# A change to a kernel

A Trainium2 kernel in raw Bass. Each change is traced through the code before it is run; then its result is given, and at the end why.

## The inputs

From the reference program:

~~~python
D_MODEL = 1024
BATCH = 1
SEQ = 256
DEPTH = 2
GRID_W = 64
CTX_LEN = 256
N_MOD = 9
D_FF = 2816
RMS_EPS = 1e-6
NEG_INF = -1e30
ROPE_THETA = 10000.0
N_MIX_GROUPS = 4
GROUP_W = D_MODEL // N_MIX_GROUPS
MIX_W = N_MIX_GROUPS * GROUP_W
MLA_HEADS = 4
MLA_NOPE = 64
MLA_ROPE = 32
MLA_V = GROUP_W // MLA_HEADS
MLA_Q_LORA = 256
MLA_KV_LORA = 128
MLA_QBLK = 128
NAT_HEADS = 4
NAT_HD = GROUP_W // NAT_HEADS
NAT_KR = 8
NAT_KC = 16
GDN_HEADS = 4
GDN_DK = 64
GDN_DV = GROUP_W // GDN_HEADS
GDN_CHUNK = 64
SSM_HEADS = 4
SSM_P = GROUP_W // SSM_HEADS
SSM_GROUPS = 2
SSM_STATE = 128
SSM_CHUNK = 128
CONV_K = 5
MLA_COLS = MLA_Q_LORA + MLA_KV_LORA + MLA_ROPE
NAT_COLS = 3 * GROUP_W
GDN_QK = GDN_HEADS * GDN_DK
GDN_QKV = 2 * GDN_QK + GDN_HEADS * GDN_DV
GDN_COLS = GDN_QKV + GROUP_W + 4 * GDN_HEADS
SSM_XBC = GROUP_W + 2 * SSM_GROUPS * SSM_STATE
SSM_COLS = GROUP_W + SSM_XBC + 2 * SSM_HEADS
IN_COLS = MLA_COLS + NAT_COLS + GDN_COLS + SSM_COLS
~~~

The reference program's inputs, by name, type and shape:

~~~text
x: float32 [1, 256, 1024]
c: float32 [1, 1024]
ctx: float32 [1, 256, 1024]
c_ctx: float32 [1024]
w_mod: float32 [2, 1024, 9216]
b_mod: float32 [2, 9216]
norm_g: float32 [2, 6, 1024]
ffn1_w1: float32 [2, 1024, 2816]
ffn1_w3: float32 [2, 1024, 2816]
ffn1_w2: float32 [2, 2816, 1024]
ffn2_w1: float32 [2, 1024, 2816]
ffn2_w3: float32 [2, 1024, 2816]
ffn2_w2: float32 [2, 2816, 1024]
w_in: float32 [2, 1024, 3256]
w_out: float32 [2, 1024, 1024]
mla_gq: float32 [2, 256]
mla_gkv: float32 [2, 128]
mla_wuq: float32 [2, 256, 384]
mla_wukv: float32 [2, 128, 512]
mla_gout: float32 [2, 256]
nat_rpb: float32 [2, 4, 15, 31]
nat_gout: float32 [2, 256]
gdn_conv_w: float32 [2, 5, 768]
gdn_a_log: float32 [2, 2, 4]
gdn_dt_bias: float32 [2, 2, 4]
gdn_gnorm: float32 [2, 64]
ssm_conv_w: float32 [2, 5, 768]
ssm_conv_b: float32 [2, 768]
ssm_a_log: float32 [2, 2, 4]
ssm_dt_bias: float32 [2, 2, 4]
ssm_d: float32 [2, 4]
ssm_gnorm: float32 [2, 256]
~~~

## The kernel

This version passes the check below. Parts that the changes do not touch are left out, as marked.

~~~python
from contextlib import ExitStack
import numpy as np
# ... lines 3 to 14 stand in the diff
C_IDENT, C_ONES, C_TRI, C_NEG, C_HALF, C_NATM = 0, 128, 256, 512, 768, 896
C_COS, C_SIN, C_ROT, C_SEL, C_LEV = 960, 1216, 1472, 1504, 1506
# ... lines 17 to 29 left out
    first = np.clip(q - window // 2, 0, grid_w - window)
# ... lines 31 to 53 left out
def trunk(nc, out, consts, x, c, ctx, c_ctx, w_mod, b_mod, norm_g, ffn1_w1, ffn1_w3, ffn1_w2,
# ... lines 55 to 57 left out
    LAYERS, D, _ = w_in.shape
    KC = D // P
    FF = ffn1_w1.shape[2]
    FB = FF // P
    LAT, CTX = x.shape[1], ctx.shape[1]
    T = LAT + CTX
    HALF = CTX
    assert LAT == CTX == 256 and D == 1024 and FF == 2816
    NMOD = w_mod.shape[2] // D
    NH = 4
# ... lines 68 to 96 stand in the diff
        gpre = sb("gpre", [P, 3, KC, 2])
        gpost = sb("gpost", [P, 3, KC, 2])
        scT = sb("scT", [P, KC, 2])
        epsc = sb("epsc", [P, 2])
# ... lines 101 to 103 left out
        small = sb("small", [P, 64])
        mlaw = sb("mlaw", [P, 2 * 384 + 512])
        ps = [es.enter_context(nc.psum_tensor(f"bank{b}", [P, 512], F32)) for b in range(8)]
        sems = {}
        def sem(name):
            if name not in sems:
                sems[name] = es.enter_context(nc.semaphore(name))
            return sems[name]
        ident = cst[:, C_IDENT:C_IDENT + P]
# ... lines 113 to 118 left out
        def view(at, *shape, parts=slice(0, P)):
            n = int(np.prod(shape))
            v = arena[parts, at:at + n]
            if len(shape) == 1:
                return v
# ... lines 124 to 135 stand in the diff
        dtr = view(8256, NT, 8)
        cT = view(8288, 3, T)
        krT = view(9824, T)
        nqkT = view(10336, 4, T)
        natv = view(12384, NT, 256)
        cin = view(13408, 12, 2, 260)
        ATT = 13408
# ... lines 143 to 150 left out
        natb = view(ATT + 9216, 2, NH, 256)
# ... lines 152 to 181 left out
        uTf = uT[:, :, :].rearrange("p k t -> p (k t)")
        PARAM_DMAS = 7 + LAYERS * 17
        def rows(w):
            return w.rearrange("(k p) n -> p k n", p=P)
        weights_landed = [sem(f"weights_landed{s}") for s in range(RING)]
# ... lines 187 to 198 stand in the diff
                count[0] += 1
                eng.drain().then_inc(met, 1)
                eng.wait_ge(met, 4 * count[0])
            return meet
        def linked(eng, s):
            count = [0]
            def link(ins):
                count[0] += 1
                ins.then_inc(s, 1)
# ... lines 208 to 213 stand in the diff
        x_ready, x_squared, x_scaled = sem("x_ready"), sem("x_squared"), sem("x_scaled")
# ... lines 215 to 243 stand in the diff
        def tile_of(d, n):
            return n if d == 0 else B_TILE[n]
        def att_units(l):
            tiles = range(NT) if l < LAYERS - 1 else (2, 3)
# ... lines 248 to 255 stand in the diff
            return [2 * h + i for h in hs for i in range(2)]
        SUBS = ((0, False), (1, True), (2, True))
        block = es.enter_context(nc.Block())
        @block.sync
# ... lines 260 to 299 stand in the diff
                sp.dma_start(xin[:, t, :], src).then_inc(params_in, 16)
            sp.dma_start(crow[0:8, :], c_ctx.rearrange("(k p) -> k p", p=P)).then_inc(params_in, 16)
            sp.dma_start(crow[8:16, :], c[0].rearrange("(k p) -> k p", p=P)).then_inc(params_in, 16)
            dmas = 7
            for l in range(LAYERS):
# ... lines 305 to 317 left out
                for at, gp, sp_ in ((0, gdn_dt_bias, ssm_dt_bias), (16, gdn_a_log, ssm_a_log)):
                    for kind, par in enumerate((gp, sp_)):
                        dst = gpar[:, l, at:at + 16].rearrange("p (d k h) -> p d k h", d=2, k=2)[:, :, kind, :]
                        rows_of.append((dst, par[l].partition_broadcast(P)))
                rows_of.append((gpar[:, l, 32:36], ssm_d[l].partition_broadcast(P)))
                for dst, src in rows_of:
                    sp.dma_start(dst, src).then_inc(params_in, 16)
                dmas += len(rows_of)
# ... lines 326 to 355 stand in the diff
        @block.tensor
        def _(pe):
            meet = meeting(pe)
            def landed(n, turn=0):
                pe.wait_ge(weights_landed[n % RING], 32 * (n // RING + 1) + 32 * turn)
            def setup():
# ... lines 362 to 367 left out
                pe.transpose(ps[1][:, 0:16], crow[0:16, :], ident[0:16, 0:16]).then_inc(setup_t, 1)
                for m in range(KC):
                    if m >= 6:
                        pe.wait_ge(setup_copied, m - 5)
                    for t in range(NT):
                        last = pe.transpose(ps[(2 + m) % 8][:, t * P:(t + 1) * P],
# ... lines 374 to 390 stand in the diff
                        last = pe.matmul(ps[6][:, t:t + 1], src(m)[:, t * P:(t + 1) * P], ones[:, 0:1],
# ... lines 392 to 394 left out
                for t in tiles:
                    last = pe.matmul(ps[5][:, t * P:(t + 1) * P], rst[:, t:t + 1].to_broadcast([P, P]),
                                     ident, start=True, stop=True)
                last.then_inc(rms_spread, 1)
            def prenorm(l, j, hs):
                pe.wait_ge(x_squared, 8 * (3 * l + j + 1))
                norm(6 * l + 2 * j, lambda m: sq[:, m, :], KC, tiles_of(hs))
# ... lines 402 to 440 stand in the diff
                        landed(n0 + j)
                        piece = j
                    pw = IN_PIECES[j][1]
                    wv = ring[:, (n0 + j) % RING, 0:KC * pw].rearrange("p (k n) -> p k n", k=KC)
# ... lines 445 to 457 left out
                    if n + 1 == NU or UNITS[n + 1][1] != j:
                        pe.drain().then_inc(pieces_done, 1)
# ... lines 460 to 699 left out
            def scan_out(l):
                pe.wait_ge(sem("scan_normed"), l + 1)
                for b, src in enumerate((o_tm, o_tm, y_tm, y_tm)):
                    for t in tiles_of(halves(l, True)):
                        last = pe.transpose(ps[b][:, t * P:(t + 1) * P],
                                            src[:, t, (b % 2) * P:(b % 2 + 1) * P], ident)
# ... lines 706 to 721 stand in the diff
            def store():
# ... lines 723 to 757 left out
        def _(act):
# ... lines 759 to 761 left out
            def setup():
# ... lines 763 to 768 left out
                A(scT[:, :, :].rearrange("p k v -> p v k"), ps[1][:, 0:16].rearrange("p (v k) -> p v k", v=2),
                  ACT.Silu).then_inc(setup_copied, 1)
                for m in range(KC):
                    act.wait_ge(setup_t, 3 + m)
# ... lines 773 to 780 stand in the diff
                A(std[:, a:b], ps[6][:, a:b], ACT.Sqrt, bias=epsc[:, 0:1], scale=1.0 / D).then_inc(rms_ready, 1)
            def prenorm(l, j, hs):
                t0 = HALF * hs[0]
                p = 3 * l + j
                for m in range(KC):
                    if p:
# ... lines 787 to 818 stand in the diff
                    bank = ps[n % 4]
                    scale = 1.0
                    if to == "cin":
                        dst, src = cin[:, b, :, 2:258], bank[:, :].rearrange("p (s n) -> p s n", s=2)
                    elif to == "krT":
                        dst, src = krT[64:96, :], bank[64:96, :]
# ... lines 825 to 830 left out
                    A(dst, src, ACT.Copy, scale=scale).then_inc(proj_copied, 1)
# ... lines 832 to 893 left out
            def invert(l):
                for t in range(NT):
# ... lines 896 to 901 left out
                    for s in range(1, N_LEVELS):
                        c0 = w0 * N_LEVELS + 2 * s
                        for d in range(2):
                            act.wait_ge(sem("p1_ready"), c0 + d + 1)
                            A(P1[:, d, :], ps[2 + d][:, :], ACT.Copy).then_inc(sem("p1_copied"), 1)
            def scan(l):
# ... lines 908 to 918 left out
                t0 = HALF * halves(l, True)[0]
                for b in range(4):
# ... lines 921 to 931 stand in the diff
                    A(view(i * 512, 512), ps[i][:, :], ACT.Copy).then_inc(sem("out_copied"), 1)
            setup()
# ... lines 934 to 939 stand in the diff
                prenorm(l, 1, both)
# ... lines 941 to 947 left out
                invert(l)
# ... lines 949 to 956 stand in the diff
            store()
        @block.vector
        def _(dve):
# ... lines 960 to 963 left out
            def wide(a, n):
                return a.unsqueeze(len(a.shape)).to_broadcast([*a.shape, n])
            def heads(a):
                return a.rearrange("p (h n) -> p h n", h=NH)
# ... lines 968 to 979 stand in the diff
                    def part(i):
                        return modT[:, (3 * j + i) * KC:(3 * j + i + 1) * KC, :]
                    g = [wide(prm[:, l, 72 + (2 * j + i) * KC:72 + (2 * j + i + 1) * KC], 2) for i in range(2)]
                    STT(gpre[:, j], part(1), 1.0, g[0], ALU.add, ALU.mult)
                    last = STT(gpost[:, j], part(2), 1.0 if j == 1 else 0.5, g[1], ALU.mult, ALU.mult)
                link(last)
                V.memset(small[:, 58:59], 0.0).then_inc(mod_ready, 1)
            def norm(n, tiles):
                dve.wait_ge(rms_ready, n + 1)
                a, b = tiles[0], tiles[-1] + 1
                V.reciprocal(rst[:, a:b], std[:, a:b]).then_inc(rstd_ready, 1)
                dve.wait_ge(rms_spread, n + 1)
            def prenorm(l, j, hs):
# ... lines 993 to 1008 stand in the diff
                TT(yacc[:, at[1]:T], yacc[:, at[1]:T], ysq[:, at[1]:T], ALU.add).then_inc(y_summed, 1)
            def postnorm(l, j, hs, y):
                t0 = HALF * hs[0]
                q = 3 * l + j
                norm(6 * l + 2 * j + 1, tiles_of(hs))
                for m in range(KC + 1):
                    if m < KC:
                        TT(y(m), y(m), ps[5][:, t0:T], ALU.mult).then_inc(y_scaled, 1)
                    if m:
                        dve.wait_ge(y_scaled, 8 * q + m)
                        for h in hs:
                            o = slice(h * HALF, (h + 1) * HALF)
                            a = h * HALF - t0
                            last = STT(xT[:, m - 1, o], y(m - 1)[:, a:a + HALF], gpost[:, j, m - 1, h:h + 1],
                                       xT[:, m - 1, o], ALU.mult, ALU.add)
# ... lines 1024 to 1044 stand in the diff
                for b in range(12):
                    dve.wait_ge(proj_copied, NU * l + CIN_UNIT[b] + 1)
                    dst = convT[:, b, :].rearrange("p (s n) -> p s n", s=2)
# ... lines 1048 to 1055 left out
            def mla_prep(l):
                dve.wait_ge(sem("c_std"), l + 1)
                V.reciprocal(rst[:, 0:8], std[:, 0:8]).then_inc(sem("c_rstd"), 1)
# ... lines 1059 to 1293 left out
            def add_out(n, ts, out_tm, from_state, within, tmp, egc, done):
# ... lines 1295 to 1307 left out
                last.then_inc(done, 1)
            def out_proj(l, hs):
                t0 = HALF * hs[0]
# ... lines 1311 to 1317 stand in the diff
            neg_a()
# ... lines 1319 to 1324 stand in the diff
                conv(l)
# ... lines 1326 to 1332 left out
                meet()
# ... lines 1334 to 1339 stand in the diff
        def _(pool):
# ... lines 1341 to 1347 left out
            for l in range(LAYERS):
                pool.wait_ge(u_dve, 8 * (3 * l + 2))
                G.memset(cin[:, :, :, 0:2], 0.0)
                G.memset(cin[:, :, :, 258:260], 0.0).then_inc(pads_zero, 1)
# ... lines 1352 to 1414 left out
~~~

## The check

Each version is built for the chip and then run in the instruction-level simulator with its race detector on. The run must end, and the outputs must be finite and agree with the reference within bounds. A version can fail by a data race, a semaphore race, a deadlock, NaN or inf, wrong values, a read of memory that it has not written, or a refusal by the build. The simulator fills memory that was never written with NaN and refuses most reads of bytes that still belong to an earlier tile.

## Change 1, to the kernel above

~~~diff
--- before.py
+++ after.py
@@ -3,12 +3,13 @@
 import concourse.bass as bass
 from concourse import mybir
 F32 = mybir.dt.float32
+F32R = mybir.dt.float32r
 ALU = mybir.AluOpType
 ACT = mybir.ActivationFunctionType
 AX = mybir.AxisListType.X
 P = 128
-RING = 3
-SLOT = 8 * 528
+RING = 4
+SLOT = 8 * 272
 EPS = 1e-6
 NEG = -1e30
 N_LEVELS = 7
@@ -68,29 +69,36 @@
     ROWS, RW = 4, 64
     NT = T // P
     MLA_SCALE, NAT_SCALE, GDN_SCALE = 96 ** -0.5, 64 ** -0.5, 64 ** -0.5
-    MOD_PIECES = NMOD * D // 512
-    UP_PIECES = FF // 256
-    DOWN_PIECES = KC
-    IN_PIECES = [(1184, 512), (1696, 528), (2224, 512), (2736, 520), (0, 416), (416, 512), (928, 256)]
-    OUT_PIECES = 2
+    PARTS = 2
+    HB = FB // PARTS
+    MOD_PIECES = NMOD * D // 256
+    IN_PIECES = [(1184, 256), (1440, 256), (1696, 256), (1952, 272), (2224, 256), (2480, 256), (2736, 256),
+                 (2992, 264), (0, 256), (256, 160), (416, 256), (672, 256), (928, 256)]
+    OUT_PIECES = D // 256
+    FFN_PIECES = [(f"{way}{part}", count) for part in range(PARTS) for way, count in (("up", HB), ("down", KC))]
     stages = []
     for l in range(LAYERS):
-        stages += [("mod", l, MOD_PIECES), ("up0", l, UP_PIECES), ("down0", l, DOWN_PIECES),
-                   ("in", l, len(IN_PIECES)), ("out", l, OUT_PIECES),
-                   ("up1", l, UP_PIECES), ("down1", l, DOWN_PIECES)]
-    FIRST_PIECE, n = {}, 0
-    for name, l, count in stages:
-        FIRST_PIECE[name, l] = n
-        n += count
+        stages += [(("mod", l), MOD_PIECES, False)]
+        stages += [((f"{name}", l, 0), count, True) for name, count in FFN_PIECES]
+        stages += [(("in", l), len(IN_PIECES), False), (("out", l), OUT_PIECES, False)]
+        stages += [((f"{name}", l, 1), count, True) for name, count in FFN_PIECES]
+    FIRST_PIECE, SPLITS_BEFORE, n_split = {}, [], 0
+    for name, count, is_split in stages:
+        FIRST_PIECE[name] = len(SPLITS_BEFORE)
+        for _ in range(count):
+            SPLITS_BEFORE.append(n_split if is_split else None)
+            n_split += is_split
     es = ExitStack()
     with es:
+        ARENA = 29184
         def sb(name, shape):
             return es.enter_context(nc.sbuf_tensor(name, shape, F32))
+        arena_at = -(-nc.sbuf_base // 32) * 32
+        arena = sb("arena", [P, ARENA])
         cst = sb("cst", [P, C_END])
         xT = sb("xT", [P, KC, T])
         uT = sb("uT", [P, KC, T])
         ring = sb("ring", [P, RING, SLOT])
-        arena = sb("arena", [P, 25696])
         prm = sb("prm", [P, LAYERS, 196])
         gpar = sb("gpar", [P, LAYERS, 36])
         modT = sb("modT", [P, NMOD * KC, 2])
@@ -124,12 +132,16 @@
             names = "abcd"[:len(shape)]
             return v.rearrange(f"p ({' '.join(names)}) -> p {' '.join(names)}",
                                **{k: s for k, s in zip(names, shape)})
-        hT = view(0, FB, T)
-        sq = view(FB * T, KC, T)
-        FT = FB * T + KC * T
-        silu_t = view(FT, 2, T)
-        ysq = view(FT + 1024, T)
-        yacc = view(FT + 1536, T)
+        def rounded(name, at, *shape):
+            return nc.alloc_sbuf_tensor_at(name, [P, *shape], F32R, offset=arena_at + 4 * at)
+        uh, ul = rounded("uh", 0, KC, T), rounded("ul", 4096, KC, T)
+        wh, wl = rounded("wh", 8192, 2, 2048), rounded("wl", 12288, 2, 2048)
+        hh, hl = rounded("hh", 16384, HB, T), rounded("hl", 22016, HB, T)
+        sq = view(16384, KC, T)
+        silu_t = view(27648, 2, T)
+        ysq = silu_t[:, 0, :]
+        yacc = view(28672, T)
+        mod_rows = [view(27648 + 256 * b, 256, parts=slice(0, 2)) for b in range(2)]
         convT = view(0, 12, T)
         zgG = view(6144, NT, 272)
         zgS = view(7232, NT, 256)
@@ -187,12 +199,15 @@
         met = sem("met")
         def landed(eng, n0, j, turns=0):
             eng.wait_ge(weights_landed[(n0 + j) % RING], 32 * ((n0 + j) // RING + 1) + 32 * turns)
-        def over_pieces(eng, count, body):
-            with eng.Fori(0, count // RING) as turn:
+        def over_pieces(eng, count, body, peel=0, last=1):
+            turns = (count - last) // RING
+            for p in range(peel * RING):
+                body(p // RING, p % RING, p)
+            with eng.Fori(peel, turns) as turn:
                 for j in range(RING):
-                    body(turn, j)
-            for j in range(count % RING):
-                body(count // RING, j)
+                    body(turn, j, None)
+            for p in range(turns * RING, count):
+                body(turns, p - turns * RING, p)
         def meeting(eng):
             count = [0]
             def meet():
@@ -208,6 +223,10 @@
                 eng.wait_ge(s, count[0])
             return link
         pieces_done = sem("pieces_done")
+        wh_ready, wl_ready = sem("wh_ready"), sem("wl_ready")
+        uh_ready, ul_ready = sem("uh_ready"), sem("ul_ready")
+        hh_ready, hl_ready = sem("hh_ready"), sem("hl_ready")
+        row_copied, row_turned = sem("row_copied"), sem("row_turned")
         params_in, mla_w_in, nat_bias_in = sem("params_in"), sem("mla_w_in"), sem("nat_bias_in")
         setup_t, setup_copied = sem("setup_t"), sem("setup_copied")
         mod_ready = sem("mod_ready")
@@ -215,29 +234,24 @@
         u_dve, u_act = sem("u_dve"), sem("u_act")
         sums_ready, rms_ready, rstd_ready, rms_spread = (
             sem("sums_ready"), sem("rms_ready"), sem("rstd_ready"), sem("rms_spread"))
-        even_up, silu_done, gated = sem("even_up"), sem("silu_done"), sem("gated")
+        w1_done, silu_done, gated = sem("w1_done"), sem("silu_done"), sem("gated")
         y_mixed, y_copied, y_sq, y_summed, y_scaled = (
             sem("y_mixed"), sem("y_copied"), sem("y_sq"), sem("y_summed"), sem("y_scaled"))
         proj_ready, proj_copied, pads_zero, conv_done, conv_act = (
             sem("proj_ready"), sem("proj_copied"), sem("pads_zero"), sem("conv_done"), sem("conv_act"))
         UNITS = []
-        for b in range(4):
-            UNITS.append(("fm", 0, b * P, P, ("cin", b)))
-        for b in range(2):
-            UNITS.append(("fm", 1, b * P, P, ("cin", 4 + b)))
-        UNITS += [(t, 1, 256, 272, ("zgG", t)) for t in range(NT)]
-        UNITS += [(t, 2, 0, 256, ("zgS", t)) for t in range(NT)]
-        for b in range(2):
-            UNITS.append(("fm", 2, 256 + b * P, P, ("cin", 6 + b)))
-        for b in range(4):
-            UNITS.append(("fm", 3, b * P, P, ("cin", 8 + b)))
-        UNITS += [(t, 3, 512, 8, ("dtr", t)) for t in range(NT)]
-        for b in range(3):
-            UNITS.append(("fm", 4, b * P, P, ("cT", b)))
-        UNITS.append(("fm", 4, 384, 32, ("krT", 0)))
-        for b in range(4):
-            UNITS.append(("fm", 5, b * P, P, ("nqkT", b)))
-        UNITS += [(t, 6, 0, 256, ("natv", t)) for t in range(NT)]
+        for j in range(3):
+            UNITS += [("fm", j, b * P, P, ("cin", 2 * j + b)) for b in range(2)]
+        UNITS += [(t, 3, 0, 272, ("zgG", t)) for t in range(NT)]
+        UNITS += [(t, 4, 0, 256, ("zgS", t)) for t in range(NT)]
+        for j in range(3):
+            UNITS += [("fm", 5 + j, b * P, P, ("cin", 6 + 2 * j + b)) for b in range(2)]
+        UNITS += [(t, 7, 256, 8, ("dtr", t)) for t in range(NT)]
+        UNITS += [("fm", 8, b * P, P, ("cT", b)) for b in range(2)]
+        UNITS += [("fm", 9, 0, P, ("cT", 2)), ("fm", 9, P, 32, ("krT", 0))]
+        for j in range(2):
+            UNITS += [("fm", 10 + j, b * P, P, ("nqkT", 2 * j + b)) for b in range(2)]
+        UNITS += [(t, 12, 0, 256, ("natv", t)) for t in range(NT)]
         NU = len(UNITS)
         CIN_UNIT = {d[1]: n for n, (_, _, _, _, d) in enumerate(UNITS) if d[0] == "cin"}
         B_TILE = (1, 0, 3, 2)
@@ -248,8 +262,10 @@
             return [(mx, t, h) for mx in range(2) for t in tiles for h in range(NH)]
         ATT_BEFORE = [sum(len(att_units(i)) for i in range(l)) for l in range(LAYERS + 1)]
         NLV = N_LEVELS - 1
-        Y_BANKS = (4, 5, 7)
-        Y_CREDIT, GATE_CREDIT = 3, 2
+        Y_BANKS = (4, 7)
+        Y_CREDIT, GATE_CREDIT = 2, 2
+        def y_before(l, j):
+            return (2 * PARTS + 1) * KC * l + (0, PARTS * KC, (PARTS + 1) * KC)[j]
         def halves(l, after):
             return (0, 1) if l < LAYERS - 1 or not after else (1,)
         def tiles_of(hs):
@@ -260,40 +276,46 @@
         def _(sp):
             def piece(n, turn, srcs):
                 if n >= RING:
-                    sp.wait_ge(pieces_done, n - RING + 1 + RING * turn)
+                    before = SPLITS_BEFORE[n - RING]
+                    if before is None:
+                        sp.wait_ge(pieces_done, n - RING + 1 + RING * turn)
+                    else:
+                        sp.wait_ge(wl_ready, before + 1 + RING * turn)
                 for dst, src in srcs:
                     sp.dma_start(dst, src).then_inc(weights_landed[n % RING], 16)
             def cols(n, k, w):
                 return ring[:, n % RING, 0:k * w].rearrange("p (k w) -> p k w", k=k)
             def stage(n0, count, srcs):
+                for j in range(RING):
+                    piece(n0 + j, 0, srcs(j, n0 + j))
                 whole = count // RING
-                if n0 == 0:
-                    for j in range(RING):
-                        piece(j, 0, srcs(j, j))
+                if whole > 1:
                     with sp.Fori(0, whole - 1) as turn:
-                        for j in range(RING):
-                            piece(RING + j, turn, srcs(turn * RING + RING + j, j))
-                else:
-                    with sp.Fori(0, whole) as turn:
-                        for j in range(RING):
+                        for j in range(RING, 2 * RING):
                             piece(n0 + j, turn, srcs(turn * RING + j, n0 + j))
-                for j in range(count % RING):
-                    piece(n0 + whole * RING + j, 0, srcs(whole * RING + j, n0 + whole * RING + j))
+                for j in range(whole * RING, count):
+                    piece(n0 + j, 0, srcs(j, n0 + j))
             def mod_srcs(wm):
                 def srcs(p, n):
-                    dst = cols(n, KC, 512)
-                    return [(dst[:, h:h + 4, :], wm[:, h:h + 4, bass.ds(p * 512, 512)]) for h in (0, 4)]
+                    dst = cols(n, KC, 256)
+                    return [(dst[:, h:h + 4, :], wm[:, h:h + 4, bass.ds(p * 256, 256)]) for h in (0, 4)]
                 return srcs
-            def up_srcs(w1, w3):
+            def up_srcs(w1, w3, part):
                 def srcs(p, n):
-                    dst = ring[:, n % RING, 0:4096].rearrange("p (w k n) -> p w k n", w=2, k=KC)
-                    return [(dst[:, i], w[:, :, bass.ds(p * 256, 256)]) for i, w in enumerate((w1, w3))]
+                    dst = ring[:, n % RING, 0:2048].rearrange("p (w k n) -> p w k n", w=2, k=KC)
+                    return [(dst[:, i], w[:, :, bass.ds(p * P + part * HB * P, P)])
+                            for i, w in enumerate((w1, w3))]
                 return srcs
-            def down_srcs(w2):
+            def down_srcs(w2, part):
                 def srcs(p, n):
-                    dst = cols(n, FB, P)
-                    return [(dst[:, h:h + 11, :], w2[:, h:h + 11, bass.ds(p * P, P)]) for h in (0, 11)]
+                    dst = cols(n, HB, P)
+                    return [(dst[:, a:b, :], w2[:, part * HB + a:part * HB + b, bass.ds(p * P, P)])
+                            for a, b in ((0, 6), (6, HB))]
                 return srcs
+            def ffn(l, f, w1, w3, w2):
+                for part in range(PARTS):
+                    stage(FIRST_PIECE[f"up{part}", l, f], HB, up_srcs(rows(w1[l]), rows(w3[l]), part))
+                    stage(FIRST_PIECE[f"down{part}", l, f], KC, down_srcs(rows(w2[l]), part))
             sp.dma_start(cst[:, :], consts[:, :]).then_inc(params_in, 16)
             for t in range(NT):
                 src = (ctx if t < 2 else x)[0, (t % 2) * P:(t % 2 + 1) * P, :]
@@ -326,30 +348,30 @@
             assert dmas == PARAM_DMAS
             for l in range(LAYERS):
                 stage(FIRST_PIECE["mod", l], MOD_PIECES, mod_srcs(rows(w_mod[l])))
-                stage(FIRST_PIECE["up0", l], UP_PIECES, up_srcs(rows(ffn1_w1[l]), rows(ffn1_w3[l])))
-                stage(FIRST_PIECE["down0", l], DOWN_PIECES, down_srcs(rows(ffn1_w2[l])))
-                sp.dma_start(mlaw[:, 0:768].rearrange("p (k n) -> p k n", k=2), rows(mla_wuq[l])
-                             ).then_inc(mla_w_in, 16)
-                sp.dma_start(mlaw[:, 768:1280], mla_wukv[l]).then_inc(mla_w_in, 16)
-                with nc.allow_non_contiguous_dma(reason="Toeplitz expansion of the window bias"):
-                    for t in range(2):
-                        for rq in range(2):
-                            for h in range(NH):
-                                at = ((l * NH + h) * 15 + 7 - (2 * t + rq)) * 31 + 15 - (RW - 1)
-                                src = bass.AP(nat_rpb.tensor, at, [(1, RW), (31, ROWS), (1, RW)])
-                                dst = natb[rq * RW:(rq + 1) * RW, t, h, :].rearrange("p (r k) -> p r k", r=ROWS)
-                                sp.dma_start(dst, src).then_inc(nat_bias_in, 16)
+                ffn(l, 0, ffn1_w1, ffn1_w3, ffn1_w2)
                 wi, wo = rows(w_in[l]), rows(w_out[l])
                 for j, (c0, w) in enumerate(IN_PIECES):
                     n = FIRST_PIECE["in", l] + j
                     dst = cols(n, KC, w)
                     piece(n, 0, [(dst[:, h:h + 4, :], wi[:, h:h + 4, c0:c0 + w]) for h in (0, 4)])
+                    if j != RING:
+                        continue
+                    sp.dma_start(mlaw[:, 0:768].rearrange("p (k n) -> p k n", k=2), rows(mla_wuq[l])
+                                 ).then_inc(mla_w_in, 16)
+                    sp.dma_start(mlaw[:, 768:1280], mla_wukv[l]).then_inc(mla_w_in, 16)
+                    with nc.allow_non_contiguous_dma(reason="Toeplitz expansion of the window bias"):
+                        for t in range(2):
+                            for rq in range(2):
+                                for h in range(NH):
+                                    at = ((l * NH + h) * 15 + 7 - (2 * t + rq)) * 31 + 15 - (RW - 1)
+                                    src = bass.AP(nat_rpb.tensor, at, [(1, RW), (31, ROWS), (1, RW)])
+                                    dst = natb[rq * RW:(rq + 1) * RW, t, h, :].rearrange("p (r k) -> p r k", r=ROWS)
+                                    sp.dma_start(dst, src).then_inc(nat_bias_in, 16)
                 for j in range(OUT_PIECES):
                     n = FIRST_PIECE["out", l] + j
-                    dst = cols(n, KC, 512)
-                    piece(n, 0, [(dst[:, h:h + 4, :], wo[:, h:h + 4, j * 512:(j + 1) * 512]) for h in (0, 4)])
-                stage(FIRST_PIECE["up1", l], UP_PIECES, up_srcs(rows(ffn2_w1[l]), rows(ffn2_w3[l])))
-                stage(FIRST_PIECE["down1", l], DOWN_PIECES, down_srcs(rows(ffn2_w2[l])))
+                    dst = cols(n, KC, 256)
+                    piece(n, 0, [(dst[:, h:h + 4, :], wo[:, h:h + 4, j * 256:(j + 1) * 256]) for h in (0, 4)])
+                ffn(l, 1, ffn2_w1, ffn2_w3, ffn2_w2)
             sp.wait_ge(sem("out_copied"), 4)
             sp.dma_start(out.rearrange("b (t p) n -> p (b t) n", p=P), view(0, 2, D)).then_inc(sem("stored"), 16)
             sp.wait_ge(sem("stored"), 16)
@@ -374,17 +396,27 @@
                                             xin[:, t, m * P:(m + 1) * P], ident)
                     last.then_inc(setup_t, 1)
             def mod(l):
-                n0 = FIRST_PIECE["mod", l]
-                def body(turn, j):
+                n0, m0 = FIRST_PIECE["mod", l], MOD_PIECES * l
+                def turn_row(turn, j, before):
+                    pe.wait_ge(row_copied, m0 + j + 1 + RING * turn)
+                    for b in range(2):
+                        last = pe.matmul(ps[7][:, bass.ds((turn * RING + j) * 4 + 2 * b, 2)],
+                                         mod_rows[before][:, b * P:(b + 1) * P], ident[0:2, 0:2],
+                                         start=True, stop=True)
+                    last.then_inc(row_turned, 1)
+                def body(turn, j, p):
                     landed(n0 + j, turn)
-                    w = ring[:, (n0 + j) % RING, 0:4096].rearrange("p (k n) -> p k n", k=KC)
-                    for b in range(4):
-                        for k in range(KC):
-                            last = pe.matmul(ps[7][:, bass.ds(turn * (RING * 8) + (j * 4 + b) * 2, 2)],
-                                             w[:, k, b * P:(b + 1) * P], scT[:, k, :],
-                                             start=k == 0, stop=k == KC - 1)
+                    if l or p is None or p >= 2:
+                        pe.wait_ge(row_copied, m0 + j - 1 + RING * turn)
+                    w = ring[:, (n0 + j) % RING, 0:2048].rearrange("p (k n) -> p k n", k=KC)
+                    for k in range(KC):
+                        last = pe.matmul(ps[j % 2][0:2, 0:256], scT[:, k, :], w[:, k, :],
+                                         start=k == 0, stop=k == KC - 1)
                     last.then_inc(pieces_done, 1)
-                over_pieces(pe, MOD_PIECES, body)
+                    if p != 0:
+                        turn_row(turn, j - 1, (j - 1) % 2)
+                over_pieces(pe, MOD_PIECES, body, peel=1, last=0)
+                turn_row(0, MOD_PIECES - 1, 1)
             def norm(n, src, blocks, tiles):
                 for t in tiles:
                     for m in range(blocks):
@@ -402,39 +434,47 @@
             def postnorm(l, j, hs):
                 pe.wait_ge(y_summed, 9 * (3 * l + j + 1))
                 norm(6 * l + 2 * j + 1, lambda m: yacc, 1, tiles_of(hs))
-            def input_ready(l, j, hs):
-                pe.wait_ge(u_dve, 8 * (3 * l + j + 1))
-                if 0 in hs:
-                    pe.wait_ge(u_act, 8 * (3 * l + j + 1))
+            def split_product(bank, w_parts, x_parts, first, last):
+                (w_hi, w_lo), (x_hi, x_lo) = w_parts, x_parts
+                pe.matmul(bank, w_hi, x_hi, start=first, stop=False)
+                pe.matmul(bank, w_hi, x_lo, start=False, stop=False)
+                return pe.matmul(bank, w_lo, x_hi, start=False, stop=last)
             def ffn(l, f, hs):
                 t0 = HALF * hs[0]
-                u, d = FIRST_PIECE[f"up{f}", l], FIRST_PIECE[f"down{f}", l]
-                i, q = 2 * l + f, 3 * l + 2 * f
-                input_ready(l, 2 * f, hs)
-                def up(turn, j):
-                    landed(u + j, turn)
-                    w = ring[:, (u + j) % RING, 0:4096].rearrange("p (w k n) -> p w k n", w=2, k=KC)
-                    for b in range(2):
-                        pe.wait_ge(gated, FB * i + 2 * j + b - 1 + GATE_CREDIT + turn * (2 * RING))
-                        for g in range(2):
+                i = 2 * l + f
+                y0 = y_before(l, 2 * f)
+                for part in range(PARTS):
+                    u, d = FIRST_PIECE[f"up{part}", l, f], FIRST_PIECE[f"down{part}", l, f]
+                    g0 = FB * i + HB * part
+                    def up(turn, j, p):
+                        b = (u + j) % 2
+                        pe.wait_ge(wl_ready, SPLITS_BEFORE[u] + j + 1 + turn * RING)
+                        pe.wait_ge(gated, g0 + j - 1 + GATE_CREDIT + turn * RING)
+                        for g, done in ((0, w1_done), (1, pieces_done)):
                             for k in range(KC):
-                                last = pe.matmul(ps[2 * b + g][:, t0:T], w[:, g, k, b * P:(b + 1) * P],
-                                                 uT[:, k, t0:T], start=k == 0, stop=k == KC - 1)
-                        last.then_inc(even_up if b == 0 else pieces_done, 1)
-                over_pieces(pe, UP_PIECES, up)
-                pe.wait_ge(gated, GATE_CREDIT + FB * (i + 1))
-                def down(turn, j):
-                    landed(d + j, turn)
-                    w = ring[:, (d + j) % RING, 0:FB * P].rearrange("p (k n) -> p k n", k=FB)
-                    pe.wait_ge(y_copied, 8 * q + j + 1 - 3 + Y_CREDIT + turn * RING)
-                    for k in range(FB):
-                        last = pe.matmul(ps[Y_BANKS[j]][:, t0:T], w[:, k, :], hT[:, k, t0:T],
-                                         start=k == 0, stop=k == FB - 1)
-                    last.then_inc(pieces_done, 1)
-                over_pieces(pe, DOWN_PIECES, down)
+                                if part == 0 and j == 0 and g == 0:
+                                    pe.wait_ge(ul_ready, KC * i + k + 1)
+                                ws = slice((g * KC + k) * P, (g * KC + k + 1) * P)
+                                last = split_product(ps[2 * (j % 2) + g][:, t0:T], (wh[:, b, ws], wl[:, b, ws]),
+                                                     (uh[:, k, t0:T], ul[:, k, t0:T]), k == 0, k == KC - 1)
+                            last.then_inc(done, 1)
+                    over_pieces(pe, HB, up)
+                    def down(turn, j, p):
+                        b = (d + j) % 2
+                        pe.wait_ge(wl_ready, SPLITS_BEFORE[d] + j + 1 + turn * RING)
+                        pe.wait_ge(y_copied, y0 + KC * part + j - 1 + Y_CREDIT + turn * RING)
+                        for k in range(HB):
+                            if j == 0:
+                                pe.wait_ge(hl_ready, g0 + k + 1 + GATE_CREDIT)
+                            ws = slice(k * P, (k + 1) * P)
+                            last = split_product(ps[Y_BANKS[j % 2]][:, t0:T], (wh[:, b, ws], wl[:, b, ws]),
+                                                 (hh[:, k, t0:T], hl[:, k, t0:T]), k == 0, k == HB - 1)
+                        last.then_inc(pieces_done, 1)
+                    over_pieces(pe, KC, down)
             def proj(l):
                 n0 = FIRST_PIECE["in", l]
-                input_ready(l, 1, (0, 1))
+                pe.wait_ge(u_dve, 8 * (3 * l + 2))
+                pe.wait_ge(u_act, 8 * (3 * l + 2))
                 piece = None
                 for n, (kind, j, c0, w, _) in enumerate(UNITS):
                     if j != piece:
@@ -706,16 +746,15 @@
                     last.then_inc(sem("scan_feature_major"), 1)
             def out_proj(l, hs):
                 t0 = HALF * hs[0]
-                q = 3 * l + 1
                 for j in range(OUT_PIECES):
                     n = FIRST_PIECE["out", l] + j
                     landed(n)
-                    w = ring[:, n % RING, 0:4096].rearrange("p (k n) -> p k n", k=KC)
-                    for b in range(4):
-                        m = 4 * j + b
-                        pe.wait_ge(y_copied, 8 * q + m + 1 - 3 + Y_CREDIT)
+                    w = ring[:, n % RING, 0:2048].rearrange("p (k n) -> p k n", k=KC)
+                    for b in range(2):
+                        m = 2 * j + b
+                        pe.wait_ge(y_copied, y_before(l, 1) + m - 1 + Y_CREDIT)
                         for k in range(KC):
-                            last = pe.matmul(ps[Y_BANKS[m % 3]][:, t0:T], w[:, k, b * P:(b + 1) * P],
+                            last = pe.matmul(ps[Y_BANKS[m % 2]][:, t0:T], w[:, k, b * P:(b + 1) * P],
                                              uT[:, k, t0:T], start=k == 0, stop=k == KC - 1)
                         last.then_inc(y_mixed, 1)
                     pe.drain().then_inc(pieces_done, 1)
@@ -773,8 +812,18 @@
                     A(xT[:, m, :], ps[(2 + m) % 8][:, :], ACT.Copy).then_inc(setup_copied, 1)
                 for l in range(LAYERS):
                     link(A(gpar[:, l, 16:32], gpar[:, l, 16:32], ACT.Exp))
-                for n in range(Y_CREDIT):
-                    A(small[:, 60 + n:61 + n], epsc[:, 0:1], ACT.Copy).then_inc(y_copied, 1)
+            def mod(l):
+                n0, m0 = FIRST_PIECE["mod", l], MOD_PIECES * l
+                def body(turn, j, p):
+                    act.wait_ge(pieces_done, n0 + j + 1 + turn * RING)
+                    if l or p is None or p >= 2:
+                        act.wait_ge(row_turned, m0 + j - 1 + turn * RING)
+                    A(mod_rows[j % 2], ps[j % 2][0:2, 0:256], ACT.Copy).then_inc(row_copied, 1)
+                over_pieces(act, MOD_PIECES, body, peel=1, last=0)
+            def round_piece(n, turn, floats):
+                act.wait_ge(weights_landed[n % RING], 32 * (n // RING + 1) + 32 * turn)
+                act.wait_ge(pieces_done, n - 1 + RING * turn)
+                A(wh[:, n % 2, 0:floats], ring[:, n % RING, 0:floats], ACT.Copy).then_inc(wh_ready, 1)
             def norm(n, tiles):
                 act.wait_ge(sums_ready, n + 1)
                 a, b = tiles[0], tiles[-1] + 1
@@ -787,32 +836,43 @@
                         act.wait_ge(x_ready, 8 * (p - 1) + m + 1)
                     A(sq[:, m, t0:T], xT[:, m, t0:T], ACT.Square).then_inc(x_squared, 1)
                 norm(6 * l + 2 * j, tiles_of(hs))
-                if 0 in hs:
-                    act.wait_ge(mod_ready, l + 1)
-                    for m in range(KC):
+                act.wait_ge(mod_ready, l + 1)
+                for m in range(KC):
+                    if 0 in hs:
                         act.wait_ge(x_scaled, 8 * p + m + 1)
                         A(uT[:, m, 0:CTX], uT[:, m, 0:CTX], ACT.Identity, scale=gpre[:, j, m, 0:1],
                           bias=modT[:, 3 * j * KC + m, 0:1]).then_inc(u_act, 1)
+                    if j != 1:
+                        act.wait_ge(u_dve, 8 * p + m + 1)
+                        if 0 in hs:
+                            act.wait_ge(u_act, 8 * p + m + 1)
+                        A(uh[:, m, t0:T], uT[:, m, t0:T], ACT.Copy).then_inc(uh_ready, 1)
             def postnorm(l, j, hs):
                 norm(6 * l + 2 * j + 1, tiles_of(hs))
             def ffn(l, f, hs):
                 t0 = HALF * hs[0]
-                u, d = FIRST_PIECE[f"up{f}", l], FIRST_PIECE[f"down{f}", l]
                 i = 2 * l + f
-                def up(turn, j):
-                    for b in range(2):
-                        if b == 0:
-                            act.wait_ge(even_up, UP_PIECES * i + j + 1 + turn * RING)
+                for part in range(PARTS):
+                    u, d = FIRST_PIECE[f"up{part}", l, f], FIRST_PIECE[f"down{part}", l, f]
+                    g0 = FB * i + HB * part
+                    def up(turn, j, p):
+                        if p is None or p < HB - 1:
+                            round_piece(u + j + 1, turn, 2048)
                         else:
-                            act.wait_ge(pieces_done, u + j + 1 + turn * RING)
-                        act.wait_ge(gated, FB * i + 2 * j + b - 1 + GATE_CREDIT + turn * (2 * RING))
-                        A(silu_t[:, b, t0:T], ps[2 * b][:, t0:T], ACT.Silu).then_inc(silu_done, 1)
-                over_pieces(act, UP_PIECES, up)
-                def down(turn, j):
-                    act.wait_ge(pieces_done, d + j + 1 + turn * RING)
-                    A(uTf[:, bass.ds(turn * (RING * T) + j * T + t0, T - t0)], ps[Y_BANKS[j]][:, t0:T],
-                      ACT.Copy).then_inc(y_copied, 1)
-                over_pieces(act, DOWN_PIECES, down)
+                            round_piece(d, 0, HB * P)
+                        act.wait_ge(w1_done, g0 + j + 1 + turn * RING)
+                        act.wait_ge(hl_ready, g0 + j - 1 + GATE_CREDIT + turn * RING)
+                        A(silu_t[:, j % 2, t0:T], ps[2 * (j % 2)][:, t0:T], ACT.Silu).then_inc(silu_done, 1)
+                        act.wait_ge(gated, g0 + j + 1 + GATE_CREDIT + turn * RING)
+                        A(hh[:, bass.ds(turn * RING + j, 1), t0:T], silu_t[:, j % 2, t0:T].unsqueeze(1),
+                          ACT.Copy).then_inc(hh_ready, 1)
+                    over_pieces(act, HB, up)
+                    def down(turn, j, p):
+                        if p is None or p < KC - 1:
+                            round_piece(d + j + 1, turn, HB * P)
+                        elif part + 1 < PARTS:
+                            round_piece(d + j + 1 + turn * RING, 0, 2048)
+                    over_pieces(act, KC, down)
             def proj(l):
                 for n, (kind, j, c0, w, (to, b)) in enumerate(UNITS):
                     act.wait_ge(proj_ready, NU * l + n + 1)
@@ -921,11 +981,6 @@
                     act.wait_ge(sem("scan_feature_major"), 4 * l + b + 1)
                     at = (195, 195, 193, 194)[b]
                     A(uT[:, 4 + b, t0:T], ps[b][:, t0:T], ACT.Copy, scale=prm[:, l, at:at + 1])
-            def out_proj(l, hs):
-                t0 = HALF * hs[0]
-                for m in range(KC):
-                    act.wait_ge(y_mixed, 8 * l + m + 1)
-                    A(view(m * T + t0, T - t0), ps[Y_BANKS[m % 3]][:, t0:T], ACT.Copy).then_inc(y_copied, 1)
             def store():
                 for i in range(4):
                     act.wait_ge(sem("out_turned"), i + 1)
@@ -934,6 +989,8 @@
             meet()
             for l in range(LAYERS):
                 both, hs = halves(l, False), halves(l, True)
+                mod(l)
+                round_piece(FIRST_PIECE["up0", l, 0], 0, 2048)
                 prenorm(l, 0, both)
                 ffn(l, 0, both)
                 postnorm(l, 0, both)
@@ -949,8 +1006,8 @@
                 meet()
                 scan(l)
                 meet()
-                out_proj(l, hs)
                 postnorm(l, 1, hs)
+                round_piece(FIRST_PIECE["up0", l, 1], 0, 2048)
                 prenorm(l, 2, hs)
                 ffn(l, 1, hs)
                 postnorm(l, 2, hs)
@@ -968,12 +1025,20 @@
             def setup():
                 V.memset(epsc[:, :], EPS).then_inc(sem("const_set"), 1)
                 for n in range(GATE_CREDIT):
-                    V.memset(small[:, 56 + n:57 + n], 0.0).then_inc(gated, 1)
+                    V.memset(small[:, 52 + n:53 + n], 0.0).then_inc(gated, 1)
+                    V.memset(small[:, 54 + n:55 + n], 0.0).then_inc(hl_ready, 1)
+                for n in range(Y_CREDIT):
+                    V.memset(small[:, 56 + n:57 + n], 0.0).then_inc(y_copied, 1)
+            def split_rest(n, s, floats):
+                dve.wait_ge(wh_ready, s + 1)
+                at = ring[:, n % RING, 0:floats]
+                TT(wl[:, n % 2, 0:floats], at, wh[:, n % 2, 0:floats].bitcast(F32), ALU.subtract
+                   ).then_inc(wl_ready, 1)
             def neg_a():
                 for l in range(LAYERS):
                     link(TS(gpar[:, l, 16:32], gpar[:, l, 16:32], -1.0, None, ALU.mult))
             def mod(l):
-                dve.wait_ge(pieces_done, FIRST_PIECE["mod", l] + MOD_PIECES)
+                dve.wait_ge(row_turned, MOD_PIECES * (l + 1))
                 pm = ps[7][:, 0:2 * NMOD * KC].rearrange("p (m v) -> p m v", v=2)
                 link(TT(modT[:, :, :], pm, wide(prm[:, l, 0:72], 2), ALU.add))
                 for j in range(3):
@@ -993,16 +1058,22 @@
                 t0 = HALF * hs[0]
                 p = 3 * l + j
                 norm(6 * l + 2 * j, tiles_of(hs))
-                for m in range(KC + 1):
+                i = 2 * l + j // 2
+                for m in range(KC + 2):
                     if m < KC:
                         TT(uT[:, m, t0:T], xT[:, m, t0:T], ps[5][:, t0:T], ALU.mult).then_inc(x_scaled, 1)
-                    if m:
+                    if 1 <= m <= KC:
                         dve.wait_ge(x_scaled, 8 * p + m)
                         b = m - 1
                         TS(uT[:, b, CTX:T], uT[:, b, CTX:T], gpre[:, j, b, 1:2],
                            modT[:, 3 * j * KC + b, 1:2], ALU.mult, ALU.add).then_inc(u_dve, 1)
-            def y_block(q, m, at, more=0):
-                dve.wait_ge(y_copied, 8 * q + m + 1 + Y_CREDIT + more)
+                    if m >= 2 and j != 1:
+                        b = m - 2
+                        dve.wait_ge(uh_ready, KC * i + b + 1)
+                        TT(ul[:, b, t0:T], uT[:, b, t0:T], uh[:, b, t0:T].bitcast(F32), ALU.subtract
+                           ).then_inc(ul_ready, 1)
+            def y_block(q, m, y1, at, more=0):
+                dve.wait_ge(y_copied, y1 + Y_CREDIT + more)
                 dve.wait_ge(y_summed, 9 * q + m + 1 + more)
                 TT(ysq[:, at[1]:T], at[0], at[0], ALU.mult).then_inc(y_sq, 1)
                 dve.wait_ge(y_sq, 8 * q + m + 1 + more)
@@ -1024,21 +1095,42 @@
                         last.then_inc(x_ready, 1)
             def ffn(l, f, hs):
                 t0 = HALF * hs[0]
-                u = FIRST_PIECE[f"up{f}", l]
                 i, q = 2 * l + f, 3 * l + 2 * f
-                hf = view(0, FB * T)
-                def up(turn, j):
-                    for b in range(2):
-                        if b == 1:
-                            dve.wait_ge(pieces_done, u + j + 1 + turn * RING)
-                        dve.wait_ge(silu_done, FB * i + 2 * j + b + 1 + turn * (2 * RING))
-                        TT(hf[:, bass.ds(turn * (2 * RING * T) + (2 * j + b) * T + t0, T - t0)],
-                           silu_t[:, b, t0:T], ps[2 * b + 1][:, t0:T], ALU.mult).then_inc(gated, 1)
-                over_pieces(dve, UP_PIECES, up)
-                V.memset(yacc[:, :], 0.0).then_inc(y_summed, 1)
-                def down(turn, j):
-                    y_block(q, j, (uTf[:, bass.ds(turn * (RING * T) + j * T + t0, T - t0)], t0), turn * RING)
-                over_pieces(dve, DOWN_PIECES, down)
+                y0 = y_before(l, 2 * f)
+                for part in range(PARTS):
+                    u, d = FIRST_PIECE[f"up{part}", l, f], FIRST_PIECE[f"down{part}", l, f]
+                    g0 = FB * i + HB * part
+                    def up(turn, j, p):
+                        if p is None or p < HB - 1:
+                            split_rest(u + j + 1, SPLITS_BEFORE[u] + j + 1 + turn * RING, 2048)
+                        else:
+                            split_rest(d, SPLITS_BEFORE[d], HB * P)
+                        dve.wait_ge(pieces_done, u + j + 1 + turn * RING)
+                        dve.wait_ge(silu_done, g0 + j + 1 + turn * RING)
+                        ht = silu_t[:, j % 2, t0:T]
+                        TT(ht, ht, ps[2 * (j % 2) + 1][:, t0:T], ALU.mult).then_inc(gated, 1)
+                        dve.wait_ge(hh_ready, g0 + j + 1 + turn * RING)
+                        at = bass.ds(turn * RING + j, 1)
+                        TT(hl[:, at, t0:T], ht.unsqueeze(1), hh[:, at, t0:T].bitcast(F32), ALU.subtract
+                           ).then_inc(hl_ready, 1)
+                    over_pieces(dve, HB, up)
+                    if part == PARTS - 1:
+                        V.memset(yacc[:, :], 0.0).then_inc(y_summed, 1)
+                    def down(turn, j, p):
+                        if p is None or p < KC - 1:
+                            split_rest(d + j + 1, SPLITS_BEFORE[d] + j + 1 + turn * RING, HB * P)
+                        elif part + 1 < PARTS:
+                            split_rest(d + KC, SPLITS_BEFORE[d] + KC, 2048)
+                        dve.wait_ge(pieces_done, d + j + 1 + turn * RING)
+                        y = uTf[:, bass.ds(turn * (RING * T) + j * T + t0, T - t0)]
+                        bank = ps[Y_BANKS[j % 2]][:, t0:T]
+                        if part == 0:
+                            V.tensor_copy(y, bank).then_inc(y_copied, 1)
+                        else:
+                            TT(y, y, bank, ALU.add).then_inc(y_copied, 1)
+                        if part == PARTS - 1:
+                            y_block(q, j, y0 + KC * part + j + 1, (y, t0), turn * RING)
+                    over_pieces(dve, KC, down)
                 postnorm(l, 2 * f, hs, lambda m: uT[:, m, t0:T])
             def conv(l):
                 dve.wait_ge(pads_zero, l + 1)
@@ -1311,7 +1403,10 @@
                 q = 3 * l + 1
                 V.memset(yacc[:, :], 0.0).then_inc(y_summed, 1)
                 for m in range(KC):
-                    y_block(q, m, (view(m * T + t0, T - t0), t0))
+                    dve.wait_ge(y_mixed, 8 * l + m + 1)
+                    y = view(m * T + t0, T - t0)
+                    V.tensor_copy(y, ps[Y_BANKS[m % 2]][:, t0:T]).then_inc(y_copied, 1)
+                    y_block(q, m, y_before(l, 1) + m + 1, (y, t0))
                 postnorm(l, 1, hs, lambda m: view(m * T + t0, T - t0))
             setup()
             meet()
@@ -1319,6 +1414,7 @@
             for l in range(LAYERS):
                 both, hs = halves(l, False), halves(l, True)
                 mod(l)
+                split_rest(FIRST_PIECE["up0", l, 0], SPLITS_BEFORE[FIRST_PIECE["up0", l, 0]], 2048)
                 prenorm(l, 0, both)
                 ffn(l, 0, both)
                 prenorm(l, 1, both)
@@ -1334,6 +1430,7 @@
                 scan(l)
                 meet()
                 out_proj(l, hs)
+                split_rest(FIRST_PIECE["up0", l, 1], SPLITS_BEFORE[FIRST_PIECE["up0", l, 1]], 2048)
                 prenorm(l, 2, hs)
                 ffn(l, 1, hs)
         @block.gpsimd
~~~

### Trace

1. Hunks in order.
 - F32R added; `RING` 3→4, `SLOT` 4224→2176 floats.
 - Piece tables rebuilt, `SPLITS_BEFORE` added; arena 29184 floats, allocated first.
 - `rounded` tensors uh/ul/wh/wl/hh/hl laid over the arena; sq, silu_t, ysq, yacc moved, mod_rows added.
 - `over_pieces` gains peel and last; new semaphores; `UNITS` regrouped over 13 pieces; `Y_BANKS` (4,7), credits 2 and 2.
 - sync: ring waits on pieces_done or wl_ready; the natb and mlaw DMAs move behind input piece 4.
 - PE: mod gives 2×256 rows turned into bank 7; FFN uses three-term products.
 - ACT: mod copies, round_piece, uh, hh; out_proj removed.
 - DVE: split_rest, ul, hl, y copies, out_proj copies.

2. Space and overlays. The arena grows by 3488 floats and the ring shrinks by 12672−8704=3968, so the total falls. uh spans 0–4096, ul to 8192, wh to 12288, wl to 16384, hh (11·512) to 22016, hl to 27648, silu_t to 28672, yacc to 29184. This fits exactly. Slots hold at most 8·272=2176 floats.

3. Piece numbering. Per layer 36+38+13+4+38=129. Layer 1 starts at odd piece 129, but `wh[:, n % 2]` and PE's `(u + j) % 2` both use the global number, and a turn adds 4. `landed` gives (n0+j)//4+1+turn, correct for any n0. For 11 pieces `over_pieces` runs turns 0 and 1, then p=8,9,10 with turn 2; for 8, turn 0, then p=4..7; for mod, p=0..3, then turns 1..8.

4. Ring reuse. `stage` with 11 does 0..3, one loop trip for 4..7, then 8..10. A split slot waits `before + 1 + RING * turn` on wl_ready; DVE increments it after reading the slot, itself after wh_ready, so both readers are finished. Other slots wait for pieces_done n−3, meaning piece n−4 is done. Each piece adds 32 to its slot semaphore, and the refill follows the consumer's wait.

5. Split buffers. Can wh be overwritten while PE or DVE reads it? `act.wait_ge(pieces_done, n - 1 + RING * turn)` means piece n−2 is finished, and PE took wl_ready before that piece. DVE's wl write waits `wh_ready, s + 1`, which carries the same order. At the last up, `round_piece(d, 0, HB * P)` needs up 9; at the last down of part 0, both engines process d+8, which is the next u. Indices agree.

6. Mod. PE writes `ps[j % 2][0:2, 0:256]`, waiting row_copied for row p−2 from p=2. ACT waits pieces_done and row_turned for p−2. `turn_row` with j−1=−1 in a loop gives row 4·turn−1, buffer 1, columns from 16·turn−4; the final call uses row 35, columns 140–143, of 144. The product is [2,128]ᵀ by the 2×2 identity, so [128,2]. DVE waits row_turned 36(l+1). In layer 1, banks 0 and 1 were released because PE's down waited every hl_ready; bank 7 because PE's postnorm waited y_summed. mod_rows lies on ysq, which the same y_summed covers before ACT's postnorm ends.

7. Up loop. PE's j waits gated g0+j+1, with two credits: item j−2 is released. Question: part 0 ends at j=10 on pair 0 and part 1 starts on pair 0 too, while the gated wait only covers item 9. Between them, down's `pe.wait_ge(hl_ready, g0 + k + 1 + GATE_CREDIT)` reaches k=10, so item 10 has been gated and subtracted. silu_t slot 0 has the same gap, closed as ACT's w1_done for part 1 follows that PE wait. ACT silu reads the even bank while PE writes the odd one. DVE rereads its in-place `ht` after hh_ready, which ACT raises after gated; the same-engine read is therefore fenced, as the Trainium skill's VectorE page requires. The multiply has one PSUM input.

8. Could engines cycle? ACT at up j wants piece u+j−1 done; PE there needs wl of u+j−1 and gated j−3, both earlier. DVE at j wants wh of u+j+1, issued first by ACT. Down: PE j needs wl d+j (DVE down j−1, before its own wait) and y copy j−2. Part 1 j=0 wants 7 copies, available from part 0. No cycle.

9. Down and sums. `y_before` gives 0, 16, 24 in 40 per layer, matching 16+8+16 copies. `TT(y, y, bank, ALU.add)` in part 1 item m: PE had waited for 7+m copies, at least m+1, so the part 0 write is complete. Banks 4 and 7 alternate and 8 is even. uT being overwritten by y: its readers made uh and ul earlier, and PE waited ul_ready. y_block's counts with `more` of 0 or 4 match y_summed 9q+m+1. In out_proj, DVE waits y_mixed, copies, then waits its own y_copied; PE waits item m−2. The removed ACT copy leaves DVE as the only incrementer of y_copied.

10. Prenorm. uh waits u_dve and, for hs with 0, u_act; i is 2l + j//2 and j=1 makes none, so KC·i counts agree. DVE's lag of two matches. uh covers out_proj's y at 0–4096: ACT's squares first wait all eight x_ready values of the preceding postnorm. For layer 1's last FFN only 256:512 is written and read.

11. Arena neighbours. natb 22624–24672 lies in hl. It is sent after input piece 4, whose slot wait is pieces_done of input piece 0, after PE's last down; sq ends at 20480. cin pads 13408–19648 touch wl, hh and sq: the pool waits u_dve 8(3l+2), after PE's rms_spread. cT, nqkT and natv over wh and wl follow proj_ready. The early round of up0 in the second half comes after the meet. hh over sq: ACT writes after gated, after PE's norm.

12. Projection columns. 1952 with 272 is old 1696+256; dtr at 2992+256=3248 is old 2736+512; krT at 256+128=384. The order and NU=36 are unchanged, and every piece has a unit, so all 13 drains occur.

13. Operand rules. Both matmul operands are F32R and written as F32R by ACT or DVE; the output is a 512-column fp32 bank. The Trainium skill does not say how F32R rounds; hi·hi, hi·lo and lo·hi keep the main residual. The use of `small` 52–57 elsewhere is not printed.

14. Forecast: no fault is met on any printed schedule. The riskiest access is part 1's reuse of bank pair 0 and silu_t slot 0, closed by the hl_ready wait in down. Residual risk lies in the overlay allocation and the rounding. The change should pass.

Verdict before the run: it passes the check (chance of passing: 77 in 100).

### Result

The version passed the check.

## Why change 1 passed

A near version failed with a data race:

~~~text
RaceCondition: Single-core race (core 0)
READ(hh_53) without proper synchronization with prior op WRITE(hh_53) which is Activation instruction #107, but this READ is only synchronized with Activation instructions through #105.
Prior Instruction I-11400 : ACT Activation wait:S[gated]>=13 out=[dt.float32r@hh_53_set+5120:[[5632, 128], [1, 512]]] in=[dt.float32@arena_set+27648:[[29184, 128], [1, 512]], 0, 1, 0] func=ActivationFunctionType.Copy  update:S[hh_ready]++1
[cut]
~~~

From that version to this one:

~~~diff
--- before.py
+++ after.py
@@ -401,6 +401,7 @@
                     pe.wait_ge(row_copied, m0 + j + 1 + RING * turn)
                     for b in range(2):
-                        last = pe.transpose(ps[7][:, bass.ds((turn * RING + j) * 4 + 2 * b, 2)],
-                                            mod_rows[before][:, b * P:(b + 1) * P], ident[0:2, 0:2])
+                        last = pe.matmul(ps[7][:, bass.ds((turn * RING + j) * 4 + 2 * b, 2)],
+                                         mod_rows[before][:, b * P:(b + 1) * P], ident[0:2, 0:2],
+                                         start=True, stop=True)
                     last.then_inc(row_turned, 1)
                 def body(turn, j, p):
@@ -465,5 +466,5 @@
                         for k in range(HB):
                             if j == 0:
-                                pe.wait_ge(hl_ready, g0 + k + 1)
+                                pe.wait_ge(hl_ready, g0 + k + 1 + GATE_CREDIT)
                             ws = slice(k * P, (k + 1) * P)
                             last = split_product(ps[Y_BANKS[j % 2]][:, t0:T], (wh[:, b, ws], wl[:, b, ws]),
~~~

The easiest break is in the gated products that `down` reads. `setup` seeds `hl_ready` with `GATE_CREDIT` = 2 increments, so a wait counts real products only if it adds those 2. `pe.wait_ge(hl_ready, g0 + k + 1 + GATE_CREDIT)` does: at part 0, layer 0, k=10 it asks for 13, which is 11 real subtractions, so `hh` and `hl` item 10 are complete.

The near version asked for `g0 + k + 1`, 11 there, which is met after 9 real subtractions (items 0 to 8). Its message fits item 10: ACT instruction #107 waits `S[gated]>=13`, which is `g0 + j + 1 + GATE_CREDIT` with j=10, and writes at offset 5120 = 10·512. The message does not name the reader; it is likely PE's matmul in `down`.

Item 9 stays safe without the credit. PE's `wl_ready` wait for piece d follows DVE's subtraction of item 9, and it also orders PE after ACT's rounding of d, likely #105. The rounding comes just before item 10's silu and `hh` copy. Only item 10 is exposed.

The deciding rule is in the code: credits seeded into a semaphore must be added to every wait that counts real work. The message confirms it.

On a chip. No chip run of this version is shown, and a pass in the simulator leaves that open.

The trace in hindsight. The forecast was right. Step 7 decided it: it asked about item 10 at the end of part 0 and closed it with `pe.wait_ge(hl_ready, g0 + k + 1 + GATE_CREDIT)`, which counts 13 − 2 = 11 real items. It used that line for bank pair 0 and silu_t slot 0, and did not test the nearer access that raced, PE's own read of `hh` item 10. Step 13 left `small` 52–57 and the F32R rounding open; the pass settles them for the simulator only.

To carry over. When a semaphore is seeded with credits and then also used by a consumer of the data, check that each wait that counts real items adds the credits, and test the last item, which may have no later instruction's ordering to cover it before the consumer reads it.
